# A change to a kernel

A Trainium2 kernel in raw Bass. Each change is traced through the code before it is run; then its result is given, and at the end why.

## The inputs

From the reference program:

~~~python
D_MODEL = 1024
BATCH = 1
SEQ = 512
DEPTH = 2
MEM_LEN = 256
D_FF = 2816
FFN_RES = 0.5
EPS = 1e-6
MIX_W = D_MODEL
CONV_W = D_MODEL // 4
CONV_LEN = 3
HG_HEAD_DIM = 64
HG_W = 3 * D_MODEL // 8
HG_HEADS = HG_W // HG_HEAD_DIM
HG_EXP_CLIP = 80.0
RW_HEAD_DIM = 64
RW_W = MIX_W - CONV_W - HG_W
RW_HEADS = RW_W // RW_HEAD_DIM
RW_DECAY_RANK = 64
RW_A_RANK = 64
RW_G_RANK = 128
RW_PROJ = 3 * RW_W + RW_DECAY_RANK + RW_A_RANK + RW_G_RANK
RW_SPLITS = (RW_W, 2 * RW_W, 3 * RW_W, 3 * RW_W + RW_DECAY_RANK, 3 * RW_W + RW_DECAY_RANK + RW_A_RANK)
RW_DECAY_SCALE = 0.606531
RW_GN_EPS = 64e-5
CONV_PROJ = 3 * CONV_W
HG_PROJ = 4 * HG_W
IN_W = CONV_PROJ + HG_PROJ + RW_PROJ
CHUNK = 64
XA_HEADS = 4
XA_HEAD_DIM = D_MODEL // XA_HEADS
DEPTH_2 = 1
A_HEADS = 4
A_QK_DIM = 64
A_V_DIM = 2 * A_QK_DIM
B_HEADS = 4
B_HEAD_DIM = 64
DILATED_PATTERNS = ((128, 1), (512, 4), (2048, 16))
DILATED_BLK = 128
C_HEADS = 4
C_HEAD_DIM = 64
IDX_HEADS = 8
IDX_DIM = 64
TOPK_MAX = 256
def setup_inputs(seed=0):
    out = dict(first_inputs(seed))
    for name, value in second_inputs(seed + 1).items():
        if name != "x":
            out[name + "_2"] = value
    return out
def setup_inputs(seed=0):
    import zlib
    import numpy as np
    out = dict(_drawn_inputs(seed))
    spreads = {}
    factors = {'conv_b': 3.071,
     'hgrn_lb_logits': 6.726,
     'hgrn_norm': 4.168,
     'rwkv_k_k': 6.96,
     'rwkv_ln_w': 4.694,
     'xattn_norm': 8.0,
     'mem_norm': 7.561,
     'ffn2_norm': 3.686,
     'lam_q1_2': 5.905,
     'lam_k1_2': 5.002,
     'norm_mem_2': 5.256,
     'norm_memkv_2': 3.691,
     'conv_b_2': 11.724,
     'lam_q2_2': 3.824,
     'lam_k2_2': 3.001}
    for name, (base, spread) in spreads.items():
        noise = np.random.default_rng([zlib.crc32(name.encode()), seed]).standard_normal(out[name].shape)
        drawn = base * np.exp(spread * noise) if base else spread * noise
        out[name] = jnp.asarray(drawn.astype(out[name].dtype))
    for name, factor in factors.items():
        out[name] = (out[name] * factor).astype(out[name].dtype)
    return out
~~~

## The kernel

This version passes the check below. Parts that the changes do not touch are left out, as marked.

~~~python
from contextlib import ExitStack, contextmanager
import math
import numpy as np
import concourse.bass as bass
from concourse import mybir
F32 = mybir.dt.float32
F32R = mybir.dt.float32r
I32 = mybir.dt.int32
ALU = mybir.AluOpType
ACT = mybir.ActivationFunctionType
AX = mybir.AxisListType
P = 128
D = 1024
S = 512
# ... lines 15 to 19 left out
C = 64
# ... lines 21 to 33 left out
LEVELS = (1, 2, 4, 8, 16, 32)
U3 = 3 * S
# ... lines 36 to 95 left out
        first, last = min(s.num for s in sems), max(s.num for s in sems)
# ... lines 97 to 106 left out
class Core:
    def __init__(self, nc, held):
        self.nc = nc
        at = (nc.sbuf_base + 31) // 32 * 32
# ... lines 111 to 157 left out
        self.ps = held.enter_context(nc.psum_tensor("ps", [P, 8, 512], F32))
        self.loaded = [held.enter_context(nc.semaphore(f"loaded{j}")) for j in range(RING)]
        self.n_loaded = [0] * RING
        self.rows = nc.dram_tensor("bias_rows", (HEADS, REACH), F32, kind="Internal").ap()
# ... lines 162 to 164 left out
    def c(self, name):
        return self.const[:, CONST[name][0]:CONST[name][0] + CONST[name][1]]
    def v1(self, name, k):
        at = self.layer * NV1 + VEC1[name][0] + k
# ... lines 169 to 173 left out
    def load_block(self, sp, j, block):
        rows, row, width = block
# ... lines 176 to 180 left out
def rms_norm(core, src, gain, n_tok=S, dst=None, parts=None):
# ... lines 182 to 185 left out
    with stage(nc, "squared", "summed", "rooted", "inverted", "scaled", "upper", "lower") as (
# ... lines 187 to 205 left out
        def _(dve):
# ... lines 207 to 209 left out
            for k in range(KD):
                to = whole[:, k, :] if parts else dst(k)
# ... lines 212 to 217 left out
class Stream:
    def __init__(self, core, halved, parted, used):
        self.core, self.halved, self.parted, self.used = core, halved, parted, used
        self.plan, self.values = [], []
        self.slot, self.before = [], []
    def add(self, part):
# ... lines 224 to 232 left out
        core, total = self.core, len(self.plan)
# ... lines 234 to 240 left out
        core.ahead = []
# ... lines 242 to 247 left out
        core, j, width = self.core, self.slot[n], self.plan[n][2]
# ... lines 249 to 253 left out
        core, j, width = self.core, self.slot[n], self.plan[n][2]
# ... lines 255 to 259 left out
    def some(self, pe, n, tiles, x, out, ready=None, aside=None, opens=True, closes=True):
        core, j = self.core, self.slot[n]
        pe.wait_ge(self.parted, n + 1)
        for k in tiles:
# ... lines 264 to 268 left out
            hi, lo = core.w_hi[j][:, k * P:(k + 1) * P], core.w_lo[j][:, k * P:(k + 1) * P]
# ... lines 270 to 294 left out
        self.core, self.sems = core, dict(zip(names, sems))
# ... lines 296 to 300 left out
        base = self.given[name]
# ... lines 302 to 306 left out
        self.base, self.no = phase.take("squared", KD), phase.take("summed", 1)
# ... lines 308 to 311 left out
        ph, core = self.phase, self.phase.core
# ... lines 313 to 317 left out
        ph, core = self.phase, self.phase.core
# ... lines 319 to 328 left out
        ph, core = self.phase, self.phase.core
# ... lines 330 to 332 left out
        ph, core = self.phase, self.phase.core
# ... lines 334 to 336 left out
        ph, core = self.phase, self.phase.core
# ... lines 338 to 347 left out
        self.columns = phase.core.small[:, 104:108]
    def scalar(self, act, k):
        super().scalar(act, k)
        ph, core = self.phase, self.phase.core
# ... lines 352 to 355 left out
        ph, core = self.phase, self.phase.core
# ... lines 357 to 365 left out
        ph, core = self.phase, self.phase.core
# ... lines 367 to 369 left out
        ph, core = self.phase, self.phase.core
# ... lines 371 to 376 left out
        ph, core = self.phase, self.phase.core
# ... lines 378 to 380 left out
        ph, core = self.phase, self.phase.core
        act.wait_ge(ph["step"], 2)
        act.activation(core.total2, core.total2, ACT.Sqrt, bias=core.eps(),
                       scale=1.0 / D).then_inc(ph["rooted2"], 1)
# ... lines 385 to 389 left out
        ph, core = self.phase, self.phase.core
# ... lines 391 to 398 left out
        ph, core = self.phase, self.phase.core
# ... lines 400 to 405 left out
        core = self.phase.core
# ... lines 407 to 424 left out
        self.phase, self.core, self.blocks, self.banks, self.norm = phase, phase.core, its_blocks, banks, norm
# ... lines 426 to 453 left out
        self.source, self.x, self.pairs = norm, x, self.n // 2
        self.base = phase.take("mixed", self.pairs)
# ... lines 456 to 481 left out
        ph, core, p = self.phase, self.core, self.base + i // 2
        self.done(dve, i)
        ps = core.ps[:, self.bank(i), :]
# ... lines 485 to 496 left out
class ConvGated(Part):
# ... lines 498 to 500 left out
        self.base = phase.take("raw_in", self.n)
# ... lines 502 to 541 left out
    def taps(self, dve, i):
        ph, n = self.phase, self.base + i
        raw, to = self.raw[:, n % 4, :], self.conv[:, n % 4, :]
# ... lines 545 to 554 left out
        ph, core, k = self.phase, self.core, p - self.base // 2
# ... lines 556 to 559 left out
        ph, core, n = self.phase, self.core, self.base + i
# ... lines 561 to 580 left out
        self.base, self.first_banks = phase.take("added", KD), first_banks
# ... lines 582 to 598 left out
        ph, core = self.phase, self.core
# ... lines 600 to 612 left out
        self.base = phase.take(self.told, self.n)
# ... lines 614 to 631 left out
class Values(Part):
    def __init__(self, phase, its_blocks, x, tok_tiles, dst, bank_of, columns, columned, first_banks=None):
        super().__init__(phase, its_blocks, ())
        self.columns, self.columned = columns, columned
        self.x, self.tok_tiles, self.dst, self.bank_of, self.first_banks = x, tok_tiles, dst, bank_of, first_banks
        self.base = phase.take("copied", 2 * tok_tiles)
    def tensor_all(self, pe):
        ph, core = self.phase, self.core
        for n in range(self.n):
# ... lines 641 to 645 left out
            for t in range(self.tok_tiles):
                out = core.ps[:, self.bank_of(g, t), :]
                for k in range(2):
                    x_hi, x_lo = [x[:, 2 * b + k, t * P:(t + 1) * P] for x in self.x]
                    hi, lo = (a[slot][:, k * 512:(k + 1) * 512] for a in (core.w_hi, core.w_lo))
# ... lines 651 to 654 left out
    def vector_all(self, dve, beside=None):
# ... lines 656 to 667 left out
class MixIn(Project):
    slots, AHEAD, LORA = 3, 2, 3
    def __init__(self, phase, io, layer, norm, first_banks):
        core = phase.core
# ... lines 672 to 693 left out
        ph, core = self.phase, self.core
# ... lines 695 to 729 left out
        ph, core = self.phase, self.core
# ... lines 731 to 791 left out
    def vector_aside(self, dve, i, link):
        ph, core, p = self.phase, self.core, self.core.big
# ... lines 794 to 846 left out
        if i in (18, 20):
# ... lines 848 to 850 left out
            for back in (1, 2):
                to = acc[:, n, back:S]
# ... lines 853 to 860 left out
class Recurrence:
    TURN_V, TURN_K, SCORES, UPDATES, INSIDE, ACROSS = 9, 10, 11, 12, 24, 25
    def __init__(self, phase, mix):
        core = phase.core
        self.phase, self.core, self.mix = phase, core, mix
# ... lines 866 to 878 left out
        at = (4 * m + c // 2) % 8 * C
        return self.core.ps[half(h), 4 + c % 2 + m // 2 * 2, at:at + C]
    def tensor(self, pe, i):
        ph, ps = self.phase, self.core.ps
# ... lines 883 to 896 left out
        if n is not None and not late:
# ... lines 898 to 905 left out
            for m, h, c in SYSTEMS:
                cols = slice(c * C, (c + 1) * C)
# ... lines 908 to 935 left out
        ph, ps = self.phase, self.core.ps
# ... lines 937 to 956 left out
    def differences(self, dve, n):
        ph, size = self.phase, LEVELS[n]
        cut = lambda a: a.rearrange("p (n s t) -> p n s t", s=2, t=size)
# ... lines 960 to 965 left out
    def form(self, dve, n):
        ph = self.phase
        cut = lambda a: a.rearrange("p (n s t) -> p n s t", s=2, t=LEVELS[n])
# ... lines 969 to 972 left out
    def pick(self, dve, n):
        ph, ps = self.phase, self.core.ps
        mask = self.core.c("eye") if n == 0 else self.core.c("lev")[:, (n - 1) * C:n * C]
# ... lines 976 to 980 left out
        size = LEVELS[n - 1] if n else C
        later = lambda a: (a.rearrange("p (k s t) -> p k s t", s=2, t=size)[:, :, 1] if n else
                           a.rearrange("p (k t) -> p k t", t=C))
        mask = later(mask).bitcast(I32)
        for bank in range(4):
            to = later(self.att[:, bank * 384:(bank + 1) * 384])
# ... lines 987 to 989 left out
    def vector(self, dve, i, link):
# ... lines 991 to 998 left out
        row = lambda a, m: a[:, m * S:(m + 1) * S]
# ... lines 1000 to 1014 left out
class Select:
# ... lines 1016 to 1020 left out
        core = phase.core
        self.phase, self.core = phase, core
# ... lines 1023 to 1041 left out
        at = (i - self.SCORES) * self.PER_BLOCK
        return range(at, at + self.PER_BLOCK) if 0 <= at < self.n_parts else ()
    def tensor(self, pe, i):
        ph, core, ps = self.phase, self.core, self.core.ps
# ... lines 1046 to 1062 left out
        ph, ps = self.phase, self.core.ps
# ... lines 1064 to 1070 left out
    def vector(self, dve, i):
        ph, core, n_rounds = self.phase, self.core, TOPK // 8
# ... lines 1073 to 1096 left out
        if 0 <= n < n_rounds:
# ... lines 1098 to 1103 left out
            for k in range(1, QT):
                row = self.work[:, k - 1, 0:(k + 1) * P]
                dve.wait_ge(maxed[k - 1], n + 1)
                dve.match_replace(row, self.best[:, k - 1, :], row, TAKEN).then_inc(out[k - 1], 1)
        if n == n_rounds - 1:
            for k in range(1, QT):
                row = self.work[:, k - 1, 0:(k + 1) * P]
                dve.wait_ge(out[k - 1], n_rounds)
                dve.tensor_scalar(row, row, -2e38, NEG, ALU.is_ge, ALU.mult).then_inc(ph["left_over"], 1)
# ... lines 1113 to 1142 left out
class Memory:
    def __init__(self, phase, dram, gain):
        self.phase, self.core, self.dram, self.gain = phase, phase.core, dram, gain
# ... lines 1146 to 1149 left out
        self.row, self.columns = self.core.big[:, 18, 0:MEM], self.core.big[:, 18, MEM:MEM + 2]
# ... lines 1151 to 1155 left out
    def vector_joins(self, dve):
        ph = self.phase
        dve.wait_ge(ph["mem_squared"], 1)
        for n, half_width in enumerate((4 * MEM, 2 * MEM, MEM)):
            if n:
                dve.wait_ge(ph["mem_joined"], n)
            dve.tensor_tensor(self.squares[:, 0:half_width], self.squares[:, 0:half_width],
                              self.squares[:, half_width:2 * half_width], ALU.add).then_inc(ph["mem_joined"], 1)
    def tensor_sum(self, pe):
        ph, ps = self.phase, self.core.ps
# ... lines 1166 to 1188 left out
class Attend:
    def __init__(self, phase, q, mk, mv, parts, n_projected, n_copied):
        self.phase, self.core, self.q, self.mk, self.mv, self.parts = phase, phase.core, q, mk, mv, parts
# ... lines 1192 to 1202 left out
        ph, ps = self.phase, self.core.ps
# ... lines 1204 to 1215 left out
        ph, ps = self.phase, self.core.ps
# ... lines 1217 to 1224 left out
        ph, ps = self.phase, self.core.ps
# ... lines 1226 to 1262 left out
        ph, ps = self.phase, self.core.ps
# ... lines 1264 to 1303 left out
        ph, ps = self.phase, self.core.ps
# ... lines 1305 to 1309 left out
    def take_turned(self, act, h, k):
        ph = self.phase
        act.wait_ge(ph["turned"], 2 * h + k + 1)
        act.activation(self.prob_t[:, h % 2, k, :], self.core.ps[:, self.turned_bank(h, k), :],
                       ACT.Copy).then_inc(ph["turned_out"], 1)
    def upper(self, act, h, d):
        ph, n = self.phase, 2 * h + d
        act.wait_ge(ph["gathered_o"], n + 1)
        act.activation(self.parts[0][:, n, :], self.core.ps[:, self.gathered_bank(h, d), :],
                       ACT.Copy).then_inc(ph["o_upper"], 1)
# ... lines 1320 to 1348 left out
class GroupNorm:
    EARLY, LATE = (0, 1, 2, 3, 4), (5, 6, 7)
    def __init__(self, phase):
        core = phase.core
        self.phase, self.core = phase, core
# ... lines 1354 to 1375 left out
    def vector_first(self, dve, m):
        if m < 3:
            dve.wait_ge(self.phase["y_meant"], m + 1)
            dve.scalar_tensor_tensor(self.y[:, m], self.core.ps[:, m, :], -1.0 / C, self.y[:, m], ALU.mult,
                                     ALU.add).then_inc(self.phase["y_centred"], 1)
# ... lines 1381 to 1383 left out
    def vector_last(self, dve):
        ph, core, y = self.phase, self.core, self.y
# ... lines 1386 to 1390 left out
        for m in range(3):
            dve.wait_ge(ph["y_scaled"], m + 1)
            dve.scalar_tensor_tensor(y[:, m], y[:, m], core.v1("ln_b", m), self.bonus[:, m], ALU.add,
                                     ALU.add).then_inc(ph["y_shifted"], 1)
# ... lines 1395 to 1400 left out
        core = phase.core
        self.phase, self.core = phase, core
# ... lines 1403 to 1443 left out
class Mixed:
    BEGUN = 4
    def __init__(self, phase, late):
        self.phase, self.core, self.late = phase, phase.core, late
        self.order = late.EARLY + late.LATE
    def upper(self, act, k):
        act.activation(self.core.xa[0][:, k, :], self.core.y[:, k, :], ACT.Copy).then_inc(self.phase["y_upper"], 1)
# ... lines 1451 to 1487 left out
    def tensor_all(self, pe, out, aside):
        st, late, ready = self.phase.stream, self.late, self.ready(pe)
        to = lambda i: self.core.ps[:, out.bank(i), :]
# ... lines 1491 to 1508 left out
        core = phase.core
# ... lines 1510 to 1512 left out
        at = phase.given["hidden"]
# ... lines 1514 to 1530 left out
class MemoryBlock:
    def __init__(self, phase, w_mixed, dram, w_q, w_k, w_v, w_o, layer, norm, gain_m, then, late):
        core, big = phase.core, phase.core.big
        self.phase, self.core = phase, core
# ... lines 1535 to 1540 left out
        self.keys = Project(phase, weights(w_k), (0, 1, 2, 3), None, lambda k: (core.mem_hi[:, k, :], core.mem_lo[:, k, :]),
                            lambda i: mk[:, i, :], MEM, source=self.memory.ready,
                            first_banks=lambda pe, i: pe.wait_ge(phase["added"], (6, 7, 8, 5)[i]), root=self.memory.row,
# ... lines 1544 to 1602 left out
def half(h):
    return slice(C * h, C * h + C)
# ... lines 1605 to 1607 left out
def by_head(ps, base, m, h, c, n=1):
    q, r = divmod(c, 2)
    col = (q % (2 // n)) * 192 * n + m * C * n
# ... lines 1611 to 1613 left out
        at = (4 * m + q) * 2
        last = pe.matmul(core.ps[:, bank, at:at + 2], squares[:, q * P:(q + 1) * P], core.c("pair")[:, 0:P:C],
                         start=True, stop=True)
# ... lines 1617 to 1624 left out
def att_of(att, m, h, c):
    at = ((h * 4 + c // 2) * 3 + m) * C
    return att[half(c % 2), at:at + C]
# ... lines 1628 to 1635 left out
def take_updates(act, ps, kv, taken, base):
    dst = kv.rearrange("p f (b q r) -> p b q r f", b=2, r=2)
    for bank in range(4):
        r, b = divmod(bank, 2)
        act.activation(dst[:, b, :, r, :], ps[:, base + bank, 0:384].rearrange("p (q f) -> p q f", q=2),
                       ACT.Copy).then_inc(taken, 1)
# ... lines 1642 to 1645 left out
def rwkv(core, layer):
    nc, ps, big = core.nc, core.ps, core.big
# ... lines 1648 to 1661 left out
    a_n, v_n, k_n, b_n = (s[n].rearrange("p (q f) -> p q f", q=4) for n in (0, 1, 6, 8))
    o, o_sq, o_roots, o_gate = three(s[2]), three(s[3]), core.small[:, 88:112], big[:, HG:HG + 3, :]
    with stage(nc, "step", "squared", "summed", "rooted", "inverted", "spread", "rated", "bonus_sum", "shifted",
# ... lines 1665 to 1677 left out
        def _(dve):
            link = chain(dve, step)
            for m in range(3):
                dve.tensor_tensor_scan(three(cum_w)[:, m], core.c("runs"), three(log_w)[:, m], 0.0, ALU.mult,
                                       ALU.add).then_inc(cum, 1)
# ... lines 1683 to 1690 left out
            link(dve.scalar_tensor_tensor(k, prod, 1.0, k, ALU.add, ALU.mult))
# ... lines 1692 to 1727 left out
        def _(pe):
# ... lines 1729 to 1753 left out
            for m in range(3):
                last = pe.matmul(ps[:, 3 + m, :], core.c("pair"), three(prod)[:, m], start=True, stop=True)
            last.then_inc(bonus_sum, 1)
            pe.wait_ge(opened, 6)
            for n, (src, _, ready, count) in enumerate(turns):
                for q in range(4):
# ... lines 1760 to 1766 left out
                    for m in range(3):
                        last = pe.transpose(ps[:, TURN_BANKS[t % len(TURN_BANKS)], m * P:(m + 1) * P],
                                            three(src)[:, m, q * P:(q + 1) * P], core.c("ident"))
                    last.then_inc(turned, 1)
        @block.scalar
        def _(act):
            for m in range(3):
                act.activation(o_sq[:, m, :], o[:, m, :], ACT.Square).then_inc(o_squared, 1)
            act.activation(core.y[:, 0:2, :], big[:, 0:2, :], ACT.Copy).then_inc(moved, 1)
# ... lines 1776 to 1787 left out
            for m in range(3):
                act.wait_ge(low_rank, m + 4)
                act.activation(three(g)[:, m], ps[:, 6 + m % 2, :], ACT.Copy).then_inc(opened, 1)
            for t in range(16):
                act.wait_ge(turned, t + 1)
                act.activation(turns[t // 4][1][:, t % 4, :], ps[:, TURN_BANKS[t % len(TURN_BANKS)], 0:384],
                               ACT.Copy).then_inc(turned_out, 1)
    n_t, ka, rb, rk, inv = s[2], s[3], s[4], s[5], s[7]
    inv_t = a[8]
    wide = lambda w: ps[:, :, 0:384].rearrange("p b (m w t) -> p w b m t", m=3, w=2)[:, w]
    place = lambda buf: buf.rearrange("p (b m t) -> p b m t", b=8, m=3)
    many = lambda mask, n, k=None: mask.unsqueeze(1).unsqueeze(1).to_broadcast([P, n, k or 24 // n, C])
# ... lines 1800 to 1805 stand in the diff
            took_tt, made_k, masked_k):
        pair_of = lambda buf, q: place(buf).rearrange("p (h q) m t -> p q h m t", h=2)[:, q]
        made_pair = lambda w, q: ps[:, 2 * q:2 * q + 2, 0:384].rearrange("p h (m w t) -> p w h m t", m=3, w=2)[:, w]
        groups = (0, 8), (8, 12)
        base = lambda n: 4 * (n % 2)
        at = lambda bank, n12: (bank + n12 // 8, slice(n12 % 8 * C, n12 % 8 * C + C))
        beside = lambda bank, w, n12: (bank + w + n12 // 8 * 2, slice(n12 % 8 * C, n12 % 8 * C + C))
# ... lines 1813 to 1826 stand in the diff
        def _(pe):
            def with_k(n):
                q, h = divmod(n, 2)
                bank = k_bank(n)
                for m in range(3):
# ... lines 1832 to 1843 left out
            for n12 in range(12):
                q, m = divmod(n12, 3)
                for h, r in CORNERS:
                    bank, cols = beside(0, h ^ r, n12)
                    last = pe.matmul(ps[half(r), bank, cols], ar[half(h), 0, m, 2 * q + r], chunks(b_hat)[half(h), m, 2 * q + r, :],
                                     start=True, stop=True)
            last.then_inc(made_i, 1)
            pe.wait_ge(masked, 8)
# ... lines 1852 to 1858 stand in the diff
            for n in range(n_merge):
                x, more, here, there = xs[n % 2], n < n_merge - 1, base(n), base(n + 1)
                for g, (lo, hi) in enumerate(groups):
                    if n:
                        pe.wait_ge(took_v, 2 * (n - 1) + g + 1)
                    else:
                        pe.wait_ge(inverse, g + 1)
                    for n12 in range(lo, hi):
                        for h, r in ((0, 0), (0, 1), (1, 0), (1, 1)):
                            bank, cols = beside(here, r, n12)
                            last = pe.matmul(ps[half(r ^ h), bank, cols], n_of(h, r, n12), inv_of(h, r, n12), start=True, stop=True)
                    last.then_inc(made_x, 1)
                pe.wait_ge(blank, n + 1)
                if n:
# ... lines 1873 to 1886 stand in the diff
                if more:
# ... lines 1888 to 1893 stand in the diff
                                bank, cols = beside(there, h ^ r, n12)
                                last = pe.matmul(ps[half(r), bank, cols], inv_t_of(h, r, n12), x_of(x, h, r, n12), start=True,
                                                 stop=True)
                        last.then_inc(made_v, 1)
                    if n:
# ... lines 1899 to 1915 stand in the diff
        def _(act):
            for buf in (inv, inv_t):
                act.activation(buf.rearrange("p (n t) -> p n t", t=C),
                               core.c("eye").unsqueeze(1).to_broadcast([P, U3 // C, C]), ACT.Copy).then_inc(eyed, 1)
            for n, size in enumerate(sizes):
# ... lines 1921 to 1937 stand in the diff
                q, h = divmod(n, 2)
                dve.wait_ge(made_k, n + 1)
                for w, (buf, mask) in enumerate(((ka, "before"), (rk, "upto"))):
                    dve.tensor_tensor(place(buf)[:, 4 * h + q],
                                      ps[:, k_bank(n), 0:384].rearrange("p (m w t) -> p w m t", m=3, w=2)[:, w],
                                      core.c(mask).unsqueeze(1).to_broadcast([P, 3, C]), ALU.mult).then_inc(masked_k, 1)
            for q in range(NCH // 2):
                dve.wait_ge(made, q + 1)
                dve.tensor_tensor(pair_of(n_t, q), made_pair(0, q), many(core.c("before"), 2, 3), ALU.mult).then_inc(masked, 1)
                dve.tensor_tensor(pair_of(rb, q), made_pair(1, q), many(core.c("upto"), 2, 3), ALU.mult).then_inc(masked, 1)
            dve.wait_ge(made_i, 1)
            dve.wait_ge(eyed, 1)
            for g, (lo, hi) in enumerate(groups):
                mask = core.c("odd").bitcast(I32).unsqueeze(1).unsqueeze(1).to_broadcast([P, 2, hi - lo, C])
# ... lines 1952 to 1961 stand in the diff
                if n == 1:
                    dve.wait_ge(eyed, 2)
                for g, (lo, hi) in enumerate(groups):
                    dve.wait_ge(made_x, 2 * n + g + 1)
                    dve.tensor_tensor(cut(both(xs[n % 2], g), 0, size), cut(two_banks(here, g), 0, size),
                                      mask.unsqueeze(1).unsqueeze(1).to_broadcast([P, 2, hi - lo, 32 // size, size]),
                                      ALU.mult).then_inc(took_x, 1)
                if n:
                    with_k(2 * n - 2)
                if more:
                    for g in range(2):
                        dve.wait_ge(made_v, 2 * n + g + 1)
                        to = cut(both(inv, g), 0, size)
                        dve.tensor_tensor(to, to, cut(two_banks(there, g), 0, size), ALU.add).then_inc(took_v, 1)
                    if n:
# ... lines 1977 to 1984 stand in the diff
    state = spare[:, 0:NCH * 384].rearrange("p (c m f) -> p c m f", c=NCH, m=3)
    y = a[5]
    head = lambda m, h: slice((2 * m + h) * C, (2 * m + h + 1) * C)
    with stage(nc, "blank", "started", "first_v", "solved", "joined", "read_out", "updated", "out_0", "taken_s", "taken_1",
               "taken_v", "scaled_w", "grown_r", "taken_kv", "state_0", "state_1", "step_0", "step_1", "crossed",
               "y_done") as (
            block, blank, started, first_v, solved, joined, read_out, updated, out_0, taken_s, taken_1, taken_v, scaled_w,
# ... lines 1992 to 1995 left out
        of_head = lambda x, h: x[:, h * U3 // 2:(h + 1) * U3 // 2].rearrange("p (b t) -> p b t", b=2)
# ... lines 1997 to 2002 left out
        token = lambda x, m, h, c: x[half(c % 2), c // 2, head(m, h)]
# ... lines 2004 to 2010 left out
                        if 2 * q + r in chunks_of:
                            yield m, h, 2 * q + r
        @block.tensor
        def _(pe):
            def solve(base, lhs, rhs, done):
# ... lines 2016 to 2022 stand in the diff
                for h, r in CORNERS:
                    pe.matmul(ps[half(h), 2 * r + b, 0:384].rearrange("p (n t) -> p n t", t=C), core.c("eye")[half(r), :],
                              core.c("eye")[half(r), :].unsqueeze(1).to_broadcast([C, 6, C]), start=True, stop=False)
            for m, h, c in each(range(1, NCH - 1)):
                last = pe.matmul(updated_at(0, m, h, c), att_of(from_state, m, h, c), token(b_n, m, h, c), start=False,
# ... lines 2028 to 2034 stand in the diff
            last.then_inc(read_out, 1)
            pe.wait_ge(taken_v, 2)
            for m, h, c in each(range(NCH - 1)):
                pe.matmul(updated_at(4, m, h, c), token(k_n, m, h, c), token(v_n, m, h, c),
                          start=(m == 0 and c // 2 % 2 == 0), stop=False)
            for m, h, c in each(range(NCH - 1)):
                last = pe.matmul(updated_at(4, m, h, c), token(b_n, m, h, c), att_of(from_v, m, h, c), start=False,
# ... lines 2042 to 2044 left out
            for m, h, c in each():
                pe.matmul(out_at(m, h, c), token(v_n, m, h, c), att_of(rk, m, h, c), start=(m % 2 == 0 and c < 2),
                          stop=False)
            for m, h, c in each():
                last = pe.matmul(out_at(m, h, c), att_of(from_v, m, h, c), att_of(rb, m, h, c), start=False, stop=False)
# ... lines 2050 to 2052 left out
            for c in range(1, NCH):
                for h, there, made in ((0, state_0, step_0), (1, state_1, step_1)):
                    pe.wait_ge(there, c)
# ... lines 2056 to 2071 left out
        def _(act):
            for dst, made, taken in ((q1, first_v, taken_1), (from_v, solved, taken_v)):
                act.wait_ge(made, 1)
                for h in range(2):
                    act.activation(of_head(dst, h), solved_of(4, h), ACT.Copy).then_inc(taken, 1)
            act.wait_ge(updated, 1)
            act.wait_ge(blank, 1)
            for h, there in ((0, state_0), (1, state_1)):
                act.activation(state[half(h), 1, :, h * C:(h + 1) * C], m3(ps[half(h), 4, 0:192]), ACT.Copy).then_inc(there, 1)
            to = kv.rearrange("p (b q r) f -> p b q r f", b=2, r=2)
            for r, b, q0, n in ((1, 0, 0, 2), (0, 0, 1, 1), (0, 1, 0, 2), (1, 1, 0, 1)):
                act.activation(to[:, b, q0:q0 + n, r, :],
                               ps[:, 4 + 2 * r + b, q0 * 192:(q0 + n) * 192].rearrange("p (q f) -> p q f", q=n),
                               ACT.Copy).then_inc(taken_kv, 1)
            act.wait_ge(out_0, 1)
            act.wait_ge(crossed, 1)
            for m in range(2):
                act.activation(apart(three(y)[:, m]), tile_out(m), ACT.Copy).then_inc(y_done, 1)
        @block.vector
        def _(dve):
            dve.wait_ge(started, 1)
            for h in range(2):
                dve.tensor_copy(of_head(from_state, h), solved_of(0, h)).then_inc(taken_s, 1)
            dve.wait_ge(joined, 1)
            to = onto_state.rearrange("p (b q r) f -> p b q r f", b=2, r=2)
            for r, b, q0, n in ((1, 0, 0, 2), (0, 0, 1, 1), (0, 1, 0, 2), (1, 1, 0, 1)):
                before = 4 * b + 2 * q0 + r - 1
                dve.tensor_tensor(
                    to[:, b, q0:q0 + n, r, :].rearrange("p q (m e) -> p q m e", m=3),
# ... lines 2101 to 2104 left out
            for m in range(3):
                to = ar[:, 1, m].rearrange("p (q r) t -> p r q t", r=2)
                dve.tensor_tensor(to, to, tile_out(m), ALU.add).then_inc(grown_r, 1)
# ... lines 2108 to 2112 left out
            for c in range(1, NCH - 1):
                for h, there, made in ((0, state_0, step_0), (1, state_1, step_1)):
                    dve.wait_ge(made, c)
                    dve.tensor_tensor(state[half(h), c + 1, :, h * C:(h + 1) * C], m3(kv[half(h), c, :]),
                                      m3(ps[half(h), 4 + h, 0:192]), ALU.add).then_inc(there, 1)
# ... lines 2118 to 2125 left out
def block2_attention(core):
    nc, ps, big = core.nc, core.ps, core.big
    bias = core.scr[:, 0:4, :].rearrange("p a t -> p (a t)").rearrange("p (h k) -> p h k", h=HEADS)
    unpicked = core.scr[:, 4, :].rearrange("p (n k) -> p n k", n=3)
    free = flat(core.scr[:, 5:9, :])
# ... lines 2131 to 2144 left out
    with stage(nc, "scored", "topped", "exped", "inverted", "shared", "turned", "turned_out", "gathered",
# ... lines 2146 to 2149 left out
        def _(pe):
# ... lines 2151 to 2168 left out
            def gather(n):
# ... lines 2170 to 2174 left out
                for k in range(i + 1):
                    cols = slice(k * P, (k + 1) * P)
# ... lines 2177 to 2195 left out
        def _(dve):
            def turn_of(n, done):
# ... lines 2198 to 2202 left out
                if new:
# ... lines 2204 to 2209 left out
                    if h >= 8 and i:
                        dve.wait_ge(scored, 2 * (n + 1))
                        dve.tensor_tensor(kept, s, unpicked[:, i - 1, 0:width].unsqueeze(1).to_broadcast([P, 2, width]),
                                          ALU.add).then_inc(picked, 1)
# ... lines 2214 to 2221 left out
                if done is not None:
# ... lines 2223 to 2226 left out
                    else:
# ... lines 2228 to 2231 left out
                        dve.scalar_tensor_tensor(first, second, stats[:, done % 4, 1, 2:3], first, ALU.mult,
                                                 ALU.add).then_inc(shared, 1)
# ... lines 2234 to 2240 left out
        def _(act):
# ... lines 2242 to 2249 left out
            def store(n):
                h, i = units[n]
                act.wait_ge(gathered, n + 1)
                to = h if h < 4 else 4 + (h - 4) // 2
                act.activation(out[:, to, i * P:(i + 1) * P], ps[:, 6 + n % 2, 0:P], ACT.Copy).then_inc(stored, 1)
            exps(0)
            exps(1)
            for n in range(len(units)):
# ... lines 2258 to 2260 left out
                for t in range(n_turns[n], n_turns[n + 1]):
                    act.wait_ge(turned, t + 1)
                    act.activation(turned_sb[:, t % 4, 0:(i + 1) * P], ps[:, 4 + t % 2, 0:(i + 1) * P],
                                   ACT.Copy).then_inc(turned_out, 1)
# ... lines 2265 to 2271 left out
    at = layer * NV1 + VEC1[name][0]
# ... lines 2273 to 2275 left out
        core = Core(nc, held)
# ... lines 2277 to 2284 left out
def setup(core, io):
# ... lines 2286 to 2288 left out
    with stage(core.nc, "const_in", "vec1_in", "vec2_in", "resid_in", "lam_in", "reach_in", "table_in", "flags_in") as (
            block, *there):
        @block.sync
        def _(sp):
            sp.dma_start(core.resid[:, :, :], io["x"]).then_inc(there[3], 16)
            sp.dma_start(core.vec2[:, :], io["vec2"]).then_inc(there[2], 16)
            sp.dma_start(core.vec1[:, :].rearrange("p (l n) -> p l n", l=L),
                         io["vec1"].rearrange("l p n -> p l n")).then_inc(there[1], 16)
            sp.dma_start(core.const[:, :], io["const"]).then_inc(there[0], 16)
            sp.dma_start(lam[0:64, 0:4], io["lam"]).then_inc(there[4], 16)
            sp.dma_start(reach_in, io["reach"]).then_inc(there[5], 16)
            sp.dma_start(table[0:32], io["rel_bias"]).then_inc(there[6], 16)
            sp.dma_start(table[32:34], io["flags"]).then_inc(there[7], 16)
            for j in range(KEPT):
                core.ahead.append(core.load_block(sp, j, (io["ffn1_in"], j, KD * P)))
            for sem in there:
# ... lines 2305 to 2308 left out
    with stage(core.nc, "step", "shifted", "exped", "prod", "summed", "weighed", "bias_made", "bias_copied") as (
# ... lines 2310 to 2353 left out
        def _(act):
            act.wait_ge(bias_made, 1)
            act.activation(bias_rows, core.ps[0:HEADS, 1:3, :].rearrange("p b x -> p (b x)")[:, 0:REACH],
                           ACT.Copy, scale=C ** 0.5).then_inc(bias_copied, 1)
# ... lines 2358 to 2362 left out
    core = phase.core
# ... lines 2364 to 2398 left out
    nc, last = core.nc, layer == L - 1
# ... lines 2400 to 2479 left out
        last = Norm(phase, v2("final2"), core.xb)
# ... lines 2481 to 2520 left out
def _layout(a):
# ... lines 2522 to 2543 left out
    cut = lambda lo, hi: w[..., lo:hi]
# ... lines 2545 to 2570 left out
    got = r.results[0]["out_0_dram"]
    return np.ascontiguousarray(got.transpose(1, 0, 2).reshape(D, S).T)[None]
~~~

## The check

Each version is built for the chip and then run in the instruction-level simulator with its race detector on. The run must end, and the outputs must be finite and agree with the reference within bounds. A version can fail by a data race, a semaphore race, a deadlock, NaN or inf, wrong values, a read of memory that it has not written, or a refusal by the build. The simulator fills memory that was never written with NaN and refuses most reads of bytes that still belong to an earlier tile.

## Change 1, to the kernel above

~~~diff
--- before.py
+++ after.py
@@ -1800,6 +1800,7 @@
     sizes = LEVELS[1:]
     n_merge = len(sizes)
     xs = [a[6], a[7]]
+    final_t = xs[1]
     with stage(nc, "made", "masked", "made_i", "inverse", "made_it", "inverse_t", "eyed", "blank", "made_x", "took_x",
                "made_v", "took_v", "made_tt", "took_tt", "made_k", "masked_k") as (
             block, made, masked, made_i, inverse, made_it, inverse_t, eyed, blank, made_x, took_x, made_v, took_v, made_tt,
@@ -1813,14 +1814,18 @@
         col = lambda w, n12: slice(w * U3 // 2 + n12 * C, w * U3 // 2 + (n12 + 1) * C)
         n_of = lambda h, r, n12: n_t[half(r), col(h, n12)]
         x_of = lambda x, h, r, n12: x[half(r ^ h), col(r, n12)]
+        by_pair = lambda w, n12: slice((2 * n12 + w) * C, (2 * n12 + w + 1) * C)
         inv_of = lambda h, r, n12: inv[half(r), col(h ^ r, n12)]
-        inv_t_of = lambda h, r, n12: inv_t[half(r ^ h), col(h, n12)]
+        inv_t_of = lambda h, r, n12: inv_t[half(r ^ h), by_pair(r, n12)]
+        pair = lambda n12: inv.rearrange("p (w n t) -> p w n t", w=2, t=C)[:, :, n12]
         both = lambda buf, g: buf.rearrange("p (r n t) -> p r n t", r=2, t=C)[:, :, groups[g][0]:groups[g][1]]
         two_banks = lambda bank, g: ps[:, bank + 2 * g:bank + 2 * g + 2, 0:(groups[g][1] - groups[g][0]) * C].rearrange(
             "p r (n t) -> p r n t", t=C)
         row = lambda bank, lo, hi: ps[:, bank + lo // 8:bank + (hi + 7) // 8, :].rearrange("p b t -> p (b t)")[:, 0:(hi - lo) * C]
         of_head = lambda t, h: t[:, h * U3 // 2:(h + 1) * U3 // 2]
         k_bank = lambda n: base((n + 1) // 2) + 3
+        turned_of = lambda g: inv_t[:, groups[g][0] * P:groups[g][1] * P]
+        turned_in = lambda bank, g: ps[:, bank + 2 * g:bank + 2, :].rearrange("p b t -> p (b t)") if g == 0 else ps[:, bank + 2, :]
         cut = lambda a, side, size: a.rearrange("p r n (k s t) -> p r n k s t", s=2, t=size)[:, :, :, :, side]
         columns = lambda t, side, size: t.rearrange("p (k s t) -> p k s t", s=2, t=size)[:, :, side]
         @block.tensor
@@ -1852,7 +1857,7 @@
             for n12 in range(12):
                 q, m = divmod(n12, 3)
                 for h, r in CORNERS:
-                    bank, cols = at(4 + 2 * h, n12)
+                    bank, cols = at(4 + 2 * r, n12)
                     last = pe.matmul(ps[half(r ^ h), bank, cols], chunks(b_hat)[half(h), m, 2 * q + r, :],
                                      ar[half(h), 0, m, 2 * q + r], start=True, stop=True)
             last.then_inc(made_it, 1)
@@ -1873,14 +1878,11 @@
                     if n >= 2:
                         pe.wait_ge(masked_k, 4 * n - 4)
                     with_k(2 * n - 2)
-                    for g, (lo, hi) in enumerate(groups):
-                        if g:
-                            pe.wait_ge(masked_k, 4 * n - 2)
+                    for lo, hi in groups:
                         for n12 in range(lo, hi):
-                            for h, r in ((0, 0), (0, 1), (1, 0), (1, 1)):
-                                bank, cols = beside(there, h, n12)
-                                last = pe.matmul(ps[half(r ^ h), bank, cols], inv_of(h, r, n12), core.c("eye")[half(r), :],
-                                                 start=True, stop=True)
+                            at_n = n12 % 4 * P
+                            last = pe.transpose(ps[:, there + n12 // 4, at_n:at_n + P], pair(n12),
+                                                core.c("ident"))
                         last.then_inc(made_tt, 1)
                 else:
                     pe.wait_ge(inverse_t, 2)
@@ -1888,6 +1890,8 @@
                     for g, (lo, hi) in enumerate(groups):
                         if n:
                             pe.wait_ge(took_tt, 2 * (n - 1) + g + 1)
+                            if g:
+                                pe.wait_ge(masked_k, 4 * n - 2)
                         pe.wait_ge(took_x, 2 * n + g + 1)
                         for n12 in range(lo, hi):
                             for h, r in ((0, 0), (0, 1), (1, 1), (1, 0)):
@@ -1899,17 +1903,20 @@
                         with_k(2 * n - 1)
                 else:
                     pe.wait_ge(took_tt, 2 * n)
-                    for r in range(2):
-                        for j, (lo, hi) in enumerate(groups):
-                            pe.matmul(ps[half(r), there + 2 + j, 0:(hi - lo) * C], core.c("eye")[half(1 - r), :],
-                                      inv_t[half(1 - r), U3 // 2 + lo * C:U3 // 2 + hi * C], start=True, stop=False)
+                    pe.wait_ge(masked_k, 4 * n - 2)
+                    for j, (lo, hi) in enumerate(groups):
+                        for h, r in ((0, 0), (0, 1), (1, 1), (1, 0)):
+                            pe.matmul(ps[half(r), there + 2 * h + j, 0:(hi - lo) * C].rearrange("p (n t) -> p n t", t=C),
+                                      core.c("eye")[half(r ^ h), :],
+                                      inv_t[half(r ^ h), :].rearrange("p (n r t) -> p r n t", r=2, t=C)[:, r, lo:hi],
+                                      start=True, stop=False)
                     for g, (lo, hi) in enumerate(groups):
                         pe.wait_ge(took_x, 2 * n + g + 1)
                         for n12 in range(lo, hi):
                             for h, r in ((0, 0), (0, 1), (1, 1), (1, 0)):
                                 bank, cols = at(there + 2 * h, n12)
-                                last = pe.matmul(ps[half(r), bank, cols], x_of(x, h, r, n12), inv_t_of(h, r, n12), start=(h == 0),
-                                                 stop=(h == 0 or n12 == hi - 1))
+                                last = pe.matmul(ps[half(r), bank, cols], x_of(x, h, r, n12), inv_t_of(h, r, n12), start=False,
+                                                 stop=(n12 == hi - 1))
                     last.then_inc(made_tt, 2)
                     with_k(2 * n - 1)
         @block.scalar
@@ -1921,17 +1928,17 @@
                 if n >= 2:
                     for g in range(2):
                         act.wait_ge(made_tt, 2 * (n - 2) + g + 1)
-                        act.activation(cut(both(inv_t, g), 1, sizes[n - 2]), cut(two_banks(base(n), g), 1, sizes[n - 2]),
+                        act.activation(columns(turned_of(g), 1, sizes[n - 2]), columns(turned_in(base(n), g), 1, sizes[n - 2]),
                                        ACT.Copy).then_inc(took_tt, 1)
                     act.wait_ge(made_v, 2 * (n - 1))
                 zeros = core.c("eye")[:, 0:1].unsqueeze(1).to_broadcast([P, U3 // 2 // size, size])
                 act.activation(columns(xs[n % 2], 1, size), zeros, ACT.Copy, scale=0.0).then_inc(blank, 1)
             for g in range(2):
                 act.wait_ge(made_tt, 2 * (n_merge - 2) + g + 1)
-                act.activation(cut(both(inv_t, g), 1, sizes[-2]), cut(two_banks(base(n_merge), g), 1, sizes[-2]),
+                act.activation(columns(turned_of(g), 1, sizes[-2]), columns(turned_in(base(n_merge), g), 1, sizes[-2]),
                                ACT.Copy).then_inc(took_tt, 1)
             act.wait_ge(made_tt, 2 * n_merge)
-            act.activation(of_head(inv_t, 1), row(base(n_merge) + 2, 0, 12), ACT.Copy).then_inc(took_tt, 1)
+            act.activation(of_head(final_t, 1), row(base(n_merge) + 2, 0, 12), ACT.Copy).then_inc(took_tt, 1)
         @block.vector
         def _(dve):
             def with_k(n):
@@ -1952,10 +1959,10 @@
                 dve.copy_predicated(both(inv, g), mask, two_banks(0, g)).then_inc(inverse, 1)
             dve.wait_ge(made_it, 1)
             dve.wait_ge(eyed, 2)
-            for h in range(2):
+            for r in range(2):
                 mask = core.c("lev")[:, 0:C].bitcast(I32).unsqueeze(1).to_broadcast([P, 12, C])
-                dve.copy_predicated(of_head(inv_t, h).rearrange("p (n t) -> p n t", t=C), mask,
-                                    row(4 + 2 * h, 0, 12).rearrange("p (n t) -> p n t", t=C)).then_inc(inverse_t, 1)
+                dve.copy_predicated(inv_t.rearrange("p (n r t) -> p r n t", r=2, t=C)[:, r], mask,
+                                    row(4 + 2 * r, 0, 12).rearrange("p (n t) -> p n t", t=C)).then_inc(inverse_t, 1)
             for n, size in enumerate(sizes):
                 more, here, there = n < n_merge - 1, base(n), base(n + 1)
                 mask = core.c("low")[:, n * 32:(n + 1) * 32].rearrange("p (k t) -> p k t", t=size)
@@ -1977,8 +1984,7 @@
                         with_k(2 * n - 1)
                 else:
                     dve.wait_ge(made_tt, 2 * n_merge)
-                    to = columns(of_head(inv_t, 0), 1, size)
-                    dve.tensor_tensor(to, to, columns(row(there, 0, 12), 1, size), ALU.add).then_inc(took_tt, 1)
+                    dve.tensor_copy(of_head(final_t, 0), row(there, 0, 12)).then_inc(took_tt, 1)
                     with_k(2 * n - 1)
     q1, from_v, from_state, onto_state = a[6], a[7], n_t, inv.rearrange("p (c f) -> p c f", c=NCH)
     kv = a[8].rearrange("p (c f) -> p c f", c=NCH)
@@ -2016,7 +2022,7 @@
                 for m, h, c in solving:
                     last = pe.matmul(solved_at(base, m, h, c), att_of(lhs, m, h, c), rhs(m, h, c), start=True, stop=True)
                 last.then_inc(done, 1)
-            solve(0, inv_t, lambda m, h, c: token(a_n, m, h, c), started)
+            solve(0, final_t, lambda m, h, c: token(a_n, m, h, c), started)
             solve(4, ka, lambda m, h, c: token(v_n, m, h, c), first_v)
             pe.wait_ge(taken_s, 2)
             for b in range(2):
@@ -2028,7 +2034,7 @@
                                  stop=last_there(m, c))
             last.then_inc(joined, 1)
             pe.wait_ge(taken_1, 2)
-            solve(4, inv_t, lambda m, h, c: att_of(q1, m, h, c), solved)
+            solve(4, final_t, lambda m, h, c: att_of(q1, m, h, c), solved)
             pe.wait_ge(scaled_w, 4)
             for m, h, c in each():
                 last = pe.matmul(out_at(m, h, c), att_of(from_state, m, h, c), att_of(rb, m, h, c), start=True, stop=True)
~~~

### Trace

1. The hunks in order.
 - (a) `final_t = xs[1]`, a new name for `a[7]`.
 - (b) `inv_t_of` moves to `by_pair(r, n12)` columns. `pair`, `turned_of` and `turned_in` are new.
 - (c) `made_it` matmuls write bank `4 + 2 * r` instead of `4 + 2 * h`.
 - (d) Corner matmuls against `eye` become 12 full transposes into banks `there`..`there+2`. The `masked_k` wait leaves this loop.
 - (e) That wait, `4 * n - 2`, moves to group 1 of the `made_v` loop.
 - (f) In the last trip all four corners are seeded through `eye`, and every product uses `start=False`.
 - (g) ACT copies use `columns(turned_of(g))`, and its last copy goes to `final_t`.
 - (h) DVE predicated copies go per `r`, strided.
 - (i) DVE's final add becomes a copy into `final_t`.
 - (j) Two `solve` calls read `final_t`.

2. Level 0, hunks (c) and (h). Each matmul writes `half(r ^ h)` of bank `4 + 2r + n12//8`. DVE copies `row(4 + 2 * r, 0, 12)` into `inv_t.rearrange("p (n r t) -> p r n t")[:, r]`, which starts at column n12*128 + r*64. `by_pair(r, n12)` is (2*n12 + r)*64, the same. The partition `half(r ^ h)` agrees with `inv_t_of`. A fixed bank and half fix h, so one row tile writes each bank and half; between two matmul writes, the Trainium skill's PSUM page raises a collision only for different row tiles in one bank × quadrant. `inverse_t` still counts 2. The old eye fill repeats every 64 columns, so the new column order leaves it valid.

3. Does the transpose put each block where `inv_t_of` looks? `pair(n12)` is `[128, 2, 64]`, with w selecting columns w*768 + n12*64. `inv_of` keeps block (h, r) at partitions `half(r)`, w = h^r. Transposed, it lands at partitions `half(h ^ r)`, columns `at_n + r*64`. n12 = 5 gives bank there+1, offset 128; in `turned_in(…, 0)` that is 512 + 128 = 640 = 5*128. n12 = 11 gives bank there+2, offset 384; in group 1 `inv_t[:, 1024:1536]` that is 1408 = 11*128. Layouts match.

4. Is the transpose operand legal? The stationary input has two free dims of 2 and 64, total 128 columns, all 128 partitions from dim 0. Output is fp32 PSUM of 128 columns, 512 bytes, and the banks are filled in four such pieces, never crossing a bank. The data in `inv` is fully written by the eye fill under `eyed` and by later updates, so no NaN enters through the wider contraction. Whether the builder's `transpose` insists on a two-dim input is not printed; the Trainium skill does not say, and an element step along the partition is an ordinary pattern.

5. Bank hazards of (d) and (e). `k_bank(2n-2)` = base(n-1)+3 = there+3. For n = 1: there = 0, k in bank 3; transposes in 0, 1, 2. For n = 3: there = 0 again, bank 3. So transposes never meet the k bank and the removed wait is not needed there. Earlier contents of there..there+2 are the X of trip n-1, whose `took_x` PE waited for in the previous `made_v` loop. Product `made_v` group 0 uses `beside`: there, there+1, after `took_tt` 2(n-1)+1, the ACT copy of exactly those two banks. Group 1 uses there+2, there+3, after `took_tt` 2n and `masked_k` 4n-2; for n = 1 that is 2, for n = 3 it is 10, both equal to two per `with_k` through index 2n-2. The relocated wait covers there+3.

6. Can the relocated wait deadlock? On DVE, trip n does `took_x` for both groups, then `with_k(2n-2)`, then waits for `made_v`. PE issued `with_k(2n-2)` and both `made_x` beforehand. DVE can therefore reach 4n-2 without `made_v`. ACT supplies `took_tt` in its iteration n+1, or after its loop for n = 4, from `made_tt` 2(n-1)+g+1 which PE has already raised; it waits for `made_v` only afterwards. No cycle.

7. ACT copy widths: `columns(..., 1, size)` over 1024 or 512 columns divides by 2*size for sizes 2 to 16. DVE updates `inv` in side-0 columns; these become rows of the transpose, while rows later in the block become side-1 columns, which are the ones copied. The rest of `inv_t` is unchanged. WAR on `inv_t`: readers of trip n-1 precede the trip-n transposes on PE, and matmuls complete in program order, so `made_tt` covers them. WAR on `inv` by DVE's `took_v` update follows `made_v`, issued after the transposes.

8. Last trip, n = 4: there = base(5) = 4, banks 4 to 7. PE waits `took_tt` 8 (loop iterations 2, 3, 4 give 6, the tail gives 2) and `masked_k` 14, which covers `with_k(6)` in bank 7. The seed for (h, r) writes `half(r)`, bank 4+2h+j, 512 columns for j = 0 and 256 for j = 1. It multiplies `eye[half(r ^ h)]` by `inv_t[half(r ^ h)]` at (r, lo:hi), which is `inv_t_of`. `start=True` clears one bank × two quadrants, and (h, r, j) names each region once, so no seed clears another. Product matmuls with `start=False` hit the same bank, half and row tile, after the seed. They add onto set bits.

9. Does adding the whole product for h = 0, formerly only side-1 columns, change values? X is masked to later rows and blanked in side-1 columns. Before this merge the inverse is block diagonal at 32, so later k reaches only later j: the side-0 columns of the product are zero. The seed already carries the old `inv_t`, so DVE's plain copy, without the add, is complete.

10. `final_t` as destination. `xs[1]` is used on odd trips, last at n = 3; n = 4 uses `xs[0]`. Both copies wait `made_tt` 10, behind every earlier PE read and, through PE's waits on `blank` and `took_x`, behind the earlier ACT and DVE writes. DVE writes columns 0:768 from banks 4, 5; ACT writes 768:1536 from banks 6, 7: disjoint. PE's trailing `with_k(7)` goes to base(4)+3 = 3, away from both.

11. Next stage: `att_of` reads `half(c % 2)` at ((h*4 + c//2)*3 + m)*64 = h*768 + n12*64, which is the head layout just copied. Suspicion: `from_v` is also `a[7]`, so could it overwrite `final_t` before the second solve reads it? ACT writes `from_v` only after `solved` 1, which the last matmul of `solve(4, final_t, …)` raises; PE completes in order. `q1` is `a[6]`, and `kv` reuses `a[8]`, which no `solve` reads any longer.

12. Weighing: the riskiest access is group 1 of `made_v` into there+3 beside DVE's k read, closed by the moved `pe.wait_ge(masked_k, 4 * n - 2)`. Next is the `from_v` alias, closed by `solved`. The residual doubt is the three-dim transpose input at the builder. The forecast is a pass.

Verdict before the run: it passes the check (chance of passing: 85 in 100).

### Result

The version was refused by the build.

~~~text
AssertionError: matmul: the stationary operand (lhsT) lowers to [[13824, 128], [768, 2], [1, 64]], which must be a [K, M] pattern with exactly one free dimension (got 3 dims including the partition dim); slice or rearrange lhsT so its free dims merge (the compiler back end: "RHS AP can only have one free dimension")
  line 2569, in build: program(nc, io, out)
  line 2287, in program: rwkv(core, layer)
  line 1831, in rwkv: @block.tensor
  line 1884, in _: last = pe.transpose(ps[:, there + n12 // 4, at_n:at_n + P], pair(n12),
~~~

## Trying a fix

The message refuses `pair(n12)` as the stationary operand: 128 partitions, then `[768, 2], [1, 64]`. `pair` takes both w halves of `inv`; they lie U3 // 2 = 768 columns apart, while each block is C = 64 wide, so the two free dims cannot merge into one. Steps 4 and 12 left this open as a doubt; the `pe.transpose` line over `pair(n12)` sets it off. A repair must give one free dim per operand and still deliver w = 0 on partitions 0 to 63 and w = 1 on 64 to 127. One instruction per w does so, with all 128 rows and 64 columns. Storing `inv` by pairs would instead add strides to every DVE update. The other stationary operands in the change, `x_of` and `att_of(final_t, ...)`, are contiguous 64-column slices.

~~~diff
--- before.py
+++ after.py
@@ -1818,5 +1818,5 @@
         inv_of = lambda h, r, n12: inv[half(r), col(h ^ r, n12)]
         inv_t_of = lambda h, r, n12: inv_t[half(r ^ h), by_pair(r, n12)]
-        pair = lambda n12: inv.rearrange("p (w n t) -> p w n t", w=2, t=C)[:, :, n12]
+        stacked = lambda w, n12: inv[:, col(w, n12)]
         both = lambda buf, g: buf.rearrange("p (r n t) -> p r n t", r=2, t=C)[:, :, groups[g][0]:groups[g][1]]
         two_banks = lambda bank, g: ps[:, bank + 2 * g:bank + 2 * g + 2, 0:(groups[g][1] - groups[g][0]) * C].rearrange(
@@ -1882,6 +1882,7 @@
                         for n12 in range(lo, hi):
                             at_n = n12 % 4 * P
-                            last = pe.transpose(ps[:, there + n12 // 4, at_n:at_n + P], pair(n12),
-                                                core.c("ident"))
+                            for w in range(2):
+                                last = pe.matmul(ps[half(w), there + n12 // 4, at_n:at_n + P], stacked(w, n12),
+                                                 core.c("ident"), start=True, stop=True)
                         last.then_inc(made_tt, 1)
                 else:
~~~

Each stationary operand is now 128 partitions by 64 adjacent columns. Against `ident` it yields a 64 by 128 block on `half(w)`, the same bytes as the intended transpose. Both products use the full row tile and separate quadrants, and `made_tt` still rises once per group, on the last product. The new risk is a 64-column output at partition 64 with 128 rows; the larger one is a fault later in the change that the build never reached. Chance of passing: 85 in 100.

The patched version passed the check.

The run confirms that the patched version builds and passes; it was not run on a chip. The patch cures the fault. It gives up the single transpose per `n12`: 24 matmuls a trip replace 12 transposes. "the same bytes as the intended transpose" was not compared. "The other stationary operands in the change" is incomplete: `core.c("eye")[half(r ^ h), :]`, `chunks(b_hat)[half(h), m, 2 * q + r, :]` and, in the `made_v` products, `inv_t_of(h, r, n12)` are others. "one free dim per operand" is too wide: the message sets that limit for the stationary operand alone.

## Why change 1 failed

The rule is the one in the build's message, which quotes the compiler back end for it: a stationary operand is a [K, M] pattern whose free dims merge into one. A moving operand may keep several, as `core.c("eye")[half(r), :].unsqueeze(1).to_broadcast([C, 6, C])` does. Before the change each corner matmul took `inv_of(h, r, n12)`, one run of 64 columns on 64 partitions, so the gap between the two halves of `inv` never entered a stationary operand.

On a chip. The build refuses this version, so no program exists and nothing reaches a chip.

The trace in hindsight. Step 4 went wrong. It formed the right shape, "two free dims of 2 and 64, total 128 columns", and then passed it because "an element step along the partition is an ordinary pattern". That holds for operands in general; the stationary operand has a narrower rule. The doubt was stated there and carried into step 12 as a residue, without weighing the stationary role separately.

The printed code gave a warning. Stationary operands such as `inv_of`, `x_of` and `core.c("eye")[half(r), :]` are each one contiguous run of columns, while multi-dim views stand as the moving operand. The rule itself is printed only in the message.

Step 3's mapping and step 5's waits agree with the code. The patched version keeps both and passed, though no run tested either alone.

To carry over. When a change feeds a new view to a matmul or transpose as the stationary operand, work out its step and count per dim and check that the free dims merge into one; two 64-column blocks 768 elements apart do not.
